# A change to a kernel

A Trainium2 kernel in Tile. Each change is traced through the code before it is run; then its result is given, and at the end why.

## The inputs

From the reference program:

~~~python
D_MODEL = 1024
BATCH = 1
SEQ = 128
DEPTH = 1
DEC_BATCH = 1
DEC_SEQ = 1024
PAST_LEN = 128
GRID_W = 64
HEAD_DIM = 64
N_HEADS_A = 8
N_KV_A = 2
N_HEADS_B = 8
N_KV_B = 2
WIDTH_A = N_HEADS_A * HEAD_DIM
WIDTH_B = N_HEADS_B * HEAD_DIM
MIX_WIDTH = WIDTH_A + WIDTH_B
KV_W_A = N_KV_A * HEAD_DIM
KV_W_B = N_KV_B * HEAD_DIM
SPLIT_SIZES = (WIDTH_A, KV_W_A, KV_W_A, WIDTH_A, WIDTH_B, KV_W_B, KV_W_B, WIDTH_B)
SPLIT_IDX = tuple(int(v) for v in np.cumsum(SPLIT_SIZES)[:-1])
IN_WIDTH = int(sum(SPLIT_SIZES))
Q_BLOCK = 128
WINDOW = 128
ROPE_THETA = 10000.0
EPS = 1e-6
NEG_INF = -1e30
kernel_name = "hybrid_parallel_gqa_window_diffusion_step"
_drawn_inputs = setup_inputs
def setup_inputs(seed: int = 0) -> dict:
    key = jax.random.key(seed)
    ks = jax.random.split(key, 20)
    f32 = jnp.float32
    nrm = lambda k, shape, s: jax.random.normal(k, shape, f32) * s
    return {
        "x_prompt": nrm(ks[0], (BATCH, SEQ, D_MODEL), 1.0),
        "x_sample": nrm(ks[1], (DEC_BATCH, DEC_SEQ, D_MODEL), 1.0),
        "cache_k_a": nrm(ks[2], (DEC_BATCH, DEPTH, PAST_LEN, N_KV_A, HEAD_DIM), 1.0),
        "cache_v_a": nrm(ks[3], (DEC_BATCH, DEPTH, PAST_LEN, N_KV_A, HEAD_DIM), 1.0),
        "cache_k_b": nrm(ks[4], (DEC_BATCH, DEPTH, PAST_LEN, N_KV_B, HEAD_DIM), 1.0),
        "cache_v_b": nrm(ks[5], (DEC_BATCH, DEPTH, PAST_LEN, N_KV_B, HEAD_DIM), 1.0),
        "c": nrm(ks[6], (DEC_BATCH, D_MODEL), 1.0),
        "c_ctx": nrm(ks[7], (D_MODEL,), 1.0),
        "w_mod": nrm(ks[8], (DEPTH, D_MODEL, 3 * D_MODEL), 0.02),
        "b_mod": nrm(ks[9], (DEPTH, 3 * D_MODEL), 0.02),
        "norm_gain": 1.0 + nrm(ks[10], (DEPTH, D_MODEL), 0.02),
        "w_in": nrm(ks[11], (DEPTH, D_MODEL, IN_WIDTH), D_MODEL ** -0.5),
        "qn_a": 1.0 + nrm(ks[12], (DEPTH, HEAD_DIM), 0.02),
        "kn_a": 1.0 + nrm(ks[13], (DEPTH, HEAD_DIM), 0.02),
        "qn_b": 1.0 + nrm(ks[14], (DEPTH, HEAD_DIM), 0.02),
        "kn_b": 1.0 + nrm(ks[15], (DEPTH, HEAD_DIM), 0.02),
        "sink_b": nrm(ks[16], (DEPTH, N_HEADS_B), 0.5),
        "w_out": nrm(ks[17], (DEPTH, MIX_WIDTH, D_MODEL), MIX_WIDTH ** -0.5),
    }
def setup_inputs(seed=0):
    import zlib
    import numpy as np
    out = dict(_drawn_inputs(seed))
    spreads = {}
    factors = {'cache_k_a': 8.0,
     'cache_v_a': 8.0,
     'cache_k_b': 7.668,
     'cache_v_b': 6.31,
     'norm_gain': 3.059,
     'qn_a': 8.0,
     'kn_a': 2.791,
     'qn_b': 8.0,
     'kn_b': 3.039,
     'sink_b': 8.0}
    for name, (base, spread) in spreads.items():
        noise = np.random.default_rng([zlib.crc32(name.encode()), seed]).standard_normal(out[name].shape)
        drawn = base * np.exp(spread * noise) if base else spread * noise
        out[name] = __import__('jax').numpy.asarray(drawn.astype(out[name].dtype))
    for name, factor in factors.items():
        out[name] = (out[name] * factor).astype(out[name].dtype)
    return out
~~~

## The kernel

This version passes the check below. Parts that the changes do not touch are left out, as marked.

~~~python
from contextlib import ExitStack
import numpy as np
import concourse.bass as bass
import concourse.tile as tile
from concourse import mybir
from concourse._compat import with_exitstack
F32 = mybir.dt.float32
F32R = mybir.dt.float32r
BF16 = mybir.dt.bfloat16
AF = mybir.ActivationFunctionType
ALU = mybir.AluOpType
AX = mybir.AxisListType
PSUM = bass.MemoryType.PSUM
DRAM = bass.MemoryType.DRAM
P = 128
D = 1024
KT = D // P
HD = 64
NT = 9
TOK = NT * P
NL = 8
GRID_W = 64
THETA = 10000.0
EPS = 1e-6
NEG = -1e30
CQ = {0: 0, 1: 1280}
# ... lines 27 to 33 stand in the diff
SPLIT_LAG = 2
# ... lines 35 to 46 stand in the diff
        e = ins.engine
        if engines is not None and e not in engines:
            continue
        if e in last:
            tc.add_manual_dep(ins, last[e].name,
                              mybir.DependencyInfo(mybir.DependencyClass.NoSync, mybir.DependencyReason.DATA),
# ... lines 53 to 66 stand in the diff
    gate_row = dram.tile([2, D], F32, name="gate_row")
    agenda = {}
    now = [0]
    def later(n, f):
        agenda.setdefault(now[0] + n, []).append(f)
    def tick():
        now[0] += 1
        for f in agenda.pop(now[0], ()):
            f()
    ps = ctx.enter_context(tc.tile_pool(name="ps", bufs=1, space=PSUM))
    BANKS = {"A": 2, "B": 2, "C": 2, "D": 1, "E": 1}
    turn = {"mm": 0, "tr": 0}
    startup, mm_tags = [True], ["BCCAAB"]
    def bank(tag, name):
        return ps.tile([P, 512], F32, tag=tag, name=name, bufs=BANKS[tag])
    def bank_mm(name):
        turn["mm"] += 1
        return bank(mm_tags[0][turn["mm"] % len(mm_tags[0])], name)
    def bank_tr(name):
        turn["tr"] += 1
        return bank("CDCE"[turn["tr"] % 4] if startup[0] else "DE"[turn["tr"] % 2], name)
    cst = ctx.enter_context(tc.tile_pool(name="cst", bufs=1))
    ident_r = cst.tile([P, P], F32R, name="ident_r")
    ident_b = cst.tile([P, P], BF16, name="ident_b")
    maskt = cst.tile([P, 2, P], BF16, name="maskt")
    sink = cst.tile([P, 8], F32, name="sink")
    nsink = cst.tile([P, 8], F32, name="nsink")
    mhalf = cst.tile([P, 8], F32, name="mhalf")
    nc.vector.memset(mhalf, -0.5)
# ... lines 96 to 102 stand in the diff
    p1 = ExitStack()
    hp = p1.enter_context(tc.tile_pool(name="hT", bufs=1))
    h_hi = hp.tile([P, KT, TOK], F32R, name="h_hi")
    h_lo = hp.tile([P, KT, TOK], F32R, name="h_lo")
    gain4 = hp.tile([P, 4, HD], F32, name="gain4")
    gsw4 = hp.tile([P, 4, HD], F32, name="gsw4")
    a_mod = hp.tile([P, KT, 2], F32, name="a_mod")
    b_col = hp.tile([P, KT, 2], F32, name="b_col")
    silc = hp.tile([P, 16], F32, name="silc")
# ... lines 112 to 114 left out
    class Weights:
        def __init__(self, cols, tag):
            self.pools = [(wrp, WRAW)] * KT
            self.cols, self.tag, self.hi, self.lo, self.raw = cols, tag, [], [], []
        def load(self):
            k = len(self.raw)
            if k == KT:
                return
            pool, bufs = self.pools[k]
            raw = pool.tile([P, 512], F32, tag="raw", name=f"raw{self.tag}_{k}", bufs=bufs)
            o = 0
            for c0, n in self.cols:
                nc.sync.dma_start(raw[:, o : o + n], w_in[P * k : P * k + P, c0 : c0 + n])
                o += n
            self.raw.append(raw)
        def load_all(self):
            for _ in range(sum(n for _, n in set(self.pools))):
                self.load()
        def split(self):
            k = len(self.hi)
            h = wp.tile([P, 512], F32R, tag="whi", name=f"whi{self.tag}_{k}")
            l = wp.tile([P, 512], F32R, tag="wlo", name=f"wlo{self.tag}_{k}")
            nc.scalar.copy(h, self.raw[k])
            eng = nc.gpsimd if self.tag in POOL_LO and k % 2 else nc.vector
            eng.tensor_tensor(l, self.raw[k], h, op=ALU.subtract)
            self.hi.append(h)
            self.lo.append(l)
            self.load()
# ... lines 143 to 179 stand in the diff
        sil2 = silc.rearrange("p (c k) -> p k c", c=2)
        sil32 = st.tile([P, KT, 32], F32, name="sil32", bufs=1)
# ... lines 182 to 190 stand in the diff
            for k in range(KT):
                a = 32 * (k % 4)
                nc.tensor.matmul(pm[a : a + 32, 0:256], sil32[:, k, :], wm[j][:, k].rearrange("p s n -> p (s n)"),
                                 start=(k < 4), stop=(k >= 4), tile_position=(0, a))
            mrows[j] = st.tile([P, 256], F32, tag="mrows", name=f"mrows{j}")
            nc.scalar.copy(mrows[j], pm[:, 0:256])
        def modulate(j):
            pm = bank_tr(f"pm{j}")
            for s in range(2):
                nc.tensor.matmul(pm[:, 2 * s : 2 * s + 2], mrows[j][:, P * s : P * s + P], sel, start=True, stop=True)
            nc.vector.tensor_scalar(a_mod[:, j, :], pm[:, 0:2], bsc1[:, j : j + 1], colt[:, 16 + j : 17 + j],
# ... lines 202 to 222 stand in the diff
            nc.vector.tensor_scalar(hf[:, :w], px[:, :w], a_mod[:, j, cond : cond + 1],
# ... lines 224 to 265 stand in the diff
            nc.vector.tensor_scalar(gain4[:, i, :], gain4[:, i, :], 0.125, None, op0=ALU.mult)
        gv = gain4.rearrange("p a (b s f) -> p (a b) s f", s=2, f=16)
        gw = gsw4.rearrange("p a (b s f) -> p (a b) s f", s=2, f=16)
        nc.vector.tensor_copy(gw[:, :, 0, :], gv[:, :, 1, :])
        nc.vector.tensor_copy(gw[:, :, 1, :], gv[:, :, 0, :])
        nc.scalar.dma_start(sink, sink_b.to_broadcast([P, 8]))
        nc.vector.tensor_scalar(nsink, sink, -1.0, None, op0=ALU.mult)
        mt32 = st.tile([P, 2, P], F32, name="mt32", bufs=1)
        nc.scalar.dma_start(mt32, k_maskt)
        nc.gpsimd.tensor_copy(maskt, mt32)
        for i in range(2):
            nc.gpsimd.memset(m_nat[i].bitcast(F32), 0.0)
            nc.vector.tensor_scalar(kl_nat[i], xn[1][:, 0:260].rearrange("p (a b) -> p a b", a=4), 0.0, 1.0,
                                    op0=ALU.mult, op1=ALU.add)
    def rope_products(pool, qn, nh, tab_c, tab_s, t, name, bufs=2):
        cb = tab_c[:, t - 1, :].unsqueeze(1).to_broadcast([P, nh, HD])
        ra = pool.tile([P, nh, HD], F32, tag="ra", name=f"ra_{name}", bufs=bufs)
        nc.gpsimd.tensor_tensor(ra, qn, cb, op=ALU.mult)
        rb = pool.tile([P, nh, HD], F32, tag="rb", name=f"rb_{name}", bufs=bufs)
# ... lines 285 to 291 left out
    def rope_tables(pool, which, wait):
        out = []
        for n, src, g in (("tcos", k_cos, gain4), ("tsin", k_sin, gsw4)):
            tab = pool.tile([P, NL, HD], F32, name=f"{n}{which}", bufs=1)
            nc.sync.dma_start(tab, src)
            later(wait, lambda tab=tab, g=g: nc.vector.tensor_tensor(
                tab, tab, g[:, which, :].unsqueeze(1).to_broadcast([P, NL, HD]), op=ALU.mult))
            out.append(tab)
        return out
    beside = [0.0, 0.0, []]
    def block(out, mm, nxt, end):
        for half in range(2):
            tick()
            for k in range(4 * half, 4 * half + 4):
                mm(k)
                if end and k >= SPLIT_LAG:
                    nxt.split()
                beside[0] += beside[1]
                while beside[0] >= 1.0 and beside[2]:
                    beside[0] -= 1.0
                    beside[2].pop(0)()
        if end:
# ... lines 314 to 340 stand in the diff
            pqv = pq.rearrange("p (h d) -> p h d", d=HD)
            v = {}
            def squares():
                sq = qt.tile([P, 8, HD], F32, tag="sq", name=f"sq{nm}")
                nc.scalar.activation(sq, pqv, AF.Square)
                ss = qt.tile([P, 8], F32, tag="ss", name=f"ss{nm}")
                nc.vector.tensor_reduce(ss, sq, axis=AX.X, op=ALU.add)
                v["r"] = rsqrt_mean(qt, ss, HD, 8, nm)
            def scale():
                qn = qt.tile([P, 8, HD], F32, tag="qn", name=f"qn{nm}")
                nc.vector.tensor_tensor(qn, pqv, v["r"].unsqueeze(2).to_broadcast([P, 8, HD]), op=ALU.mult)
                v["qn"] = qn
                if t:
                    v["rot"] = rope_products(qt, qn, 8, *tabs[m], t, nm)
            def high():
                qf = qt.tile([P, 8, HD], F32, tag="qf", name=f"qf{nm}")
                if t:
                    nc.vector.tensor_tensor(qf, *v["rot"], op=ALU.add)
# ... lines 359 to 365 stand in the diff
                nc.vector.tensor_tensor(v["qs"][:, :, 1, :], v["qf"], v["qs"][:, :, 0, :], op=ALU.subtract)
            def turned():
                qo = qt.tile([P, 1024], F32R, tag="qo", name=f"qo{nm}")
                for g in range(2):
                    ptq = bank_tr(f"pt{nm}_{g}")
                    for h in range(4):
                        nc.tensor.transpose(ptq[:, P * h : P * h + P].bitcast(F32R),
# ... lines 373 to 386 stand in the diff
                    nxt.load_all()
                    if m == 0:
# ... lines 389 to 421 stand in the diff
    khb = kv.tile([P, 2, 12, P], F32R, name="khb")
    klb = kv.tile([65, 2, 9, P], F32R, name="klb")
    khp = kv.tile([P, 4, P], F32R, name="khp")
    klp = kv.tile([65, 4, P], F32R, name="klp")
    v_hi = kv.tile([P, 2, 20, 2, HD], F32R, name="v_hi")
    v_lo = kv.tile([P, 2, 20, HD], F32R, name="v_lo")
    POS = [0, 2, 3, 5, 6, 8, 9, 11]
    with tc.tile_pool(name="kt", bufs=2) as kt:
        W_GB.pools[WRAW : WRAW + 2] = [(kt, 2)] * 2
        sg_tile.append(lambda n: kt.tile([P, 4, 2, HD], F32R, tag="kh", name=n).rearrange(
            "p a b d -> p (a b d)").bitcast(F32))
        kc = kt.tile([P, 4, HD], F32, tag="kf", name="kc")
        vc = kt.tile([P, 4, HD], F32, tag="kf", name="vc").rearrange("p (m g) d -> p m g d", m=2)
        for m in range(2):
            for b in range(0, 20, 4):
                later(4 + b // 2 + m, lambda m=m, b=b: nc.gpsimd.tensor_scalar(
                    v_hi[:, m, b : b + 4, 1, :], gain4, 0.0, 1.0, op0=ALU.mult, op1=ALU.add))
# ... lines 439 to 441 left out
        tabs = []
        for n, src in (("kcos", k_cos), ("ksin", k_sin)):
            tabs.append(kt.tile([P, NL, HD], F32, name=n, bufs=1))
            nc.sync.dma_start(tabs[-1], src)
        def put_keys(kf, blk, idx, nm, n):
# ... lines 447 to 451 left out
            def low():
                nc.vector.tensor_tensor(kl_nat[idx % 2][:, :, 0:HD], kf, v["kh"][:, :, 0, :], op=ALU.subtract)
            def turned():
# ... lines 455 to 483 left out
        def key(pk, t, idx):
            nm = f"k{t}"
            pkv = pk.rearrange("p (m s g d) -> p m s g d", m=2, s=2, g=2)
            v = {}
            def squares():
                sq = kt.tile([P, 2, 2, HD], F32, tag="sq", name=f"sq{nm}", bufs=1)
                nc.scalar.activation(sq, pkv[:, :, 0], AF.Square)
                ss = kt.tile([P, 4], F32, tag="ss", name=f"ss{nm}")
# ... lines 492 to 499 left out
            def scale():
# ... lines 501 to 509 left out
            def final():
# ... lines 511 to 517 left out
                put_keys(kf, t if t else -1, idx, nm, 0)
                tick_now()
            for d, f in ((1, squares), (3, scale), (4, final)):
                later(d, f)
        def tick_now():
            for f in agenda.pop(now[0], ()):
                f()
        put_keys(kc, 0, 0, "c", 2)
        later(1, lambda: nc.scalar.copy(v_hi[:, :, 0:2, 0, :], vc))
        later(2, lambda: nc.vector.tensor_tensor(v_lo[:, :, 0:2, :], vc, v_hi[:, :, 0:2, 0, :], op=ALU.subtract))
        order = [0] + list(range(1, NT))
        for n, t in enumerate(order):
            if n == NT - 2:
                W_GB.load_all()
# ... lines 532 to 544 stand in the diff
        t, m, g = units[i]
        qt_ = qp.tile([P, 512], F32R, tag="qt", name=f"qt{i}", bufs=4)
        nc.sync.dma_start(qt_.bitcast(F32), q_dram[t][m][:, 512 * g : 512 * g + 512])
        qtile[i] = qt_
    def max_items(i):
        t, m, g = units[i]
        out = []
        def first():
            u_mx = qp.tile([P, 4, 3], F32, tag="mx", name=f"mx{i}")
            mxtile[i] = u_mx
        def item(h, b):
            if h == 0 and b == 0:
                first()
            mx = mxtile[i]
# ... lines 559 to 566 stand in the diff
            else:
                p0 = 0 if t == 1 else POS[t - 2]
                p1_ = 12 if t == NL else POS[t] + 1
# ... lines 570 to 576 stand in the diff
            nc.sync.dma_start(qb_[0:64, :].bitcast(F32), q_dram[t][m][0:64, 512 * g : 512 * g + 512])
            qbtile[i] = qb_
            mx = mxtile.pop(i)
            mn = m_nat[i % 2]
            ex = None
            if t > 0 and m == 0:
                m4 = qp.tile([P, 4], F32, tag="m4", name=f"m4{i}")
                nc.vector.tensor_reduce(m4, mx, axis=AX.X, op=ALU.max)
            else:
                m4 = mx[:, :, 0]
            if m == 0:
                nc.vector.tensor_scalar(mn[:, :, 0], m4, -1.0, None, op0=ALU.mult)
            else:
                hs = slice(4 * g, 4 * g + 4)
                nc.vector.scalar_tensor_tensor(mn[:, :, 0], m4, -1.0, nsink[:, hs], op0=ALU.mult, op1=ALU.min)
                ex = qp.tile([P, 4], F32, tag="ex", name=f"ex{i}")
                nc.vector.tensor_tensor(ex, mn[:, :, 0], sink[:, hs], op=ALU.add)
# ... lines 594 to 597 left out
            if m == 1:
                later(1, parts)
            later(TURN + m, transpose)
        def transpose():
            mn = m_nat[i % 2]
            pt = bank("E", f"ptm{i}")
# ... lines 604 to 612 stand in the diff
    mask32 = wrp.tile([P, 512], F32, tag="raw", name="mask32")
    nc.sync.dma_start(mask32, k_mask)
    later(2, lambda: nc.vector.tensor_copy(mask, mask32))
    for i in range(EARLY):
        u_load(i)
    beside[2] += [f for i in range(EARLY) for _, f in max_items(i)]
    beside[:2] = 0.0, (len(beside[2]) + 0.5) / 64
    for _ in gb:
# ... lines 621 to 627 left out
    w3 = ctx.enter_context(tc.tile_pool(name="w3", bufs=4, side="right"))
    wo = ctx.enter_context(tc.tile_pool(name="wo", bufs=1))
# ... lines 630 to 636 left out
    w2 = ctx.enter_context(tc.tile_pool(name="w2", bufs=2, side="right"))
    wo_hi = wo.tile([P, KT, D], F32R, name="wo_hi")
    wo_lo = wo.tile([P, KT, D], F32R, name="wo_lo")
    def load_wo(i):
        n, k = divmod(i, KT)
        cs = slice(512 * n, 512 * n + 512)
        raw = w2.tile([P, 512], F32, tag="yt", name=f"wraw{k}_{n}")
# ... lines 644 to 646 left out
    def blocks(t, m, g):
# ... lines 648 to 651 left out
        for b in range(9):
# ... lines 653 to 660 left out
            out.append((kh, kl, v_hi[:, m, j], v_lo[:, m, j, :], mi))
        return out
    sgl, pvb, og = {}, {}, {}
    nsl = [0]
    outq, held, rest = [], [0], [0.0]
    def load_gate(i):
        if i < NU:
            t, m, g = units[i]
# ... lines 669 to 675 stand in the diff
        s = bank("B", f"st{i}_{b}")
        nc.tensor.matmul(s, kh, qtile[i], start=True, stop=False)
        if mi is not None:
            nc.tensor.matmul(s, ident_b, maskt[:, mi, :].unsqueeze(1).to_broadcast([P, 4, P]),
                             start=False, stop=False)
        nc.tensor.matmul(s, kl, qbtile[i][0:65, :], start=False, stop=True)
        pe = w3.tile([P, 512], F32, tag="pe", name=f"pe{i}_{b}", bufs=2)
        nc.scalar.activation(pe, s, AF.Exp)
        ph = w3.tile([P, 512], F32R, tag="ph", name=f"ph{i}_{b}")
        nsl[0] += 1
        nc.scalar.copy(ph, pe)
        pl = w3.tile([P, 512], F32R, tag="pl", name=f"pl{i}_{b}")
        if nsl[0] % 4 == 0:
            later(1, lambda: nc.vector.tensor_tensor(pl, pe, ph, op=ALU.subtract))
# ... lines 690 to 692 left out
    def values(i, b, last, blk, ph, pl):
        t, m, g = units[i]
        _, _, vh, vl, _ = blk
# ... lines 696 to 711 left out
        def gated():
            rs = v["rs"]
            nc.vector.tensor_tensor(rs, rs, sgl.pop(i).rearrange("p h n -> p (h n)"), op=ALU.mult)
            load_gate(i + 2)
            of = w2.tile([P, 2, P], F32, tag="of", name=f"of{i}")
            pvv = pv[0:64, :].rearrange("p (c s n) -> p c s n", s=2, n=P)
            srv = rs.rearrange("p (c s n) -> p c s n", s=2, n=P)
            for s in range(2):
                nc.vector.tensor_tensor(of[64 * s : 64 * s + 64], pvv[:, :, s, :], srv[:, :, s, :], op=ALU.mult)
            v["of"] = of
        def parts():
            while held[0] == NOG:
                outq.pop(0)()
            held[0] += 1
            oh = ogp.tile([P, 2, P], F32R, tag="ogh", name=f"ogh{i}")
            ol = ogp.tile([P, 2, P], F32R, tag="ogl", name=f"ogl{i}")
            nc.scalar.copy(oh, v["of"])
            og.setdefault(t, []).append((oh, ol))
            later(1, lambda: nc.vector.tensor_tensor(ol, v["of"], oh, op=ALU.subtract))
# ... lines 731 to 744 stand in the diff
                nc.sync.dma_start(yt[n], x_tile[t][:, cs])
                gt[n] = gate[:, cs]
                if t == 0:
                    gt[n] = w3.tile([P, 512], F32, tag="pe", name=f"gt{n}", bufs=2)
                    nc.sync.dma_start(gt[n], gate_row[1:2, cs].to_broadcast([P, 512]))
            oh, ol = (a[:, k % 2, :] for a in og[t][k // 2])
            a, w = ((oh, wo_hi), (oh, wo_lo), (ol, wo_hi))[p]
            nc.tensor.matmul(po[n], a, w[:, k, cs], start=(k == 0 and p == 0), stop=(k == KT - 1 and p == 2))
# ... lines 753 to 759 stand in the diff
        if last:
            return [lambda n=n, k=k, p=p: mm(n, k, p)
                    for ks in ((0, 1, 2, 3, 4, 5), (6, 7)) for n in range(2) for k in ks for p in range(3)]
        return [lambda n=n, k=k, p=p: mm(n, k, p) for n in range(2) for k in range(KT) for p in range(3)]
    slots, start = [], []
    for i in range(NU):
# ... lines 766 to 772 stand in the diff
    for i in range(NU - 1, EARLY - 1, -1):
        at = start[i] - LEAD
        for cost, f in reversed(max_items(i)):
            at = min(at, free) - cost * MAXRATE
            free = at
            plan.append((i, at, f))
    plan.reverse()
    first, seen = 0, set()
    for n, (i, at, f) in enumerate(plan):
        ends = n + 1 == len(plan) or plan[n + 1][0] != i
        load_from = start[i - 3] - 1 if i >= 4 else 0
        done_from = max(start[i - 3] - 1, (start[i - 4] + LAG + 1) * units[i - 4][1]) if i >= 4 else 0
        lo = done_from if f.__name__ == "finish" else load_from
        first = max(first, int(at), lo, 0)
        if i not in seen:
            seen.add(i)
# ... lines 789 to 792 left out
    credit, live = 0.0, []
# ... lines 794 to 818 left out
def _consts():
    f = np.float32
    inv = (f(THETA) ** (-np.arange(16, dtype=f) / f(16))).astype(f)
    tok = np.arange(NL * P)
    row = (tok // GRID_W).astype(f)
    col = (tok % GRID_W).astype(f)
    ar, ac = row[:, None] * inv[None, :], col[:, None] * inv[None, :]
    ang = np.concatenate([ar, ar, ac, ac], axis=-1).astype(np.float64)
    sign = np.concatenate([-np.ones(16), np.ones(16)] * 2)
    lay = lambda a: np.ascontiguousarray(a.astype(f).reshape(NL, P, HD).transpose(1, 0, 2))
    i = np.arange(P)
    q, k = i[:, None], i[None, :]
    prev = np.where(k >= q, 0.0, NEG).astype(f)
    nxt = np.where(k <= q, 0.0, NEG).astype(f)
    z = np.zeros((P, 2 * P), f)
    return {
        "k_ident": np.eye(P, dtype=f),
        "k_cos": lay(np.cos(ang)),
        "k_sin": lay(np.sin(ang) * sign),
# ... lines 838 to 845 stand in the diff
    import concourse.bacc as _bacc
    import concourse.tile as _tile
    from concourse import mybir as _mybir
# ... lines 849 to 854 stand in the diff
        a = _np.ascontiguousarray(a)
        arrays[f"in_{name}_dram"] = a
        args.append(nc.dram_tensor(f"in_{name}_dram", a.shape, _mybir.dt.from_np(a.dtype), kind="ExternalInput").ap())
    for i, (shape, dtype) in enumerate(_OUTS):
        dt = _mybir.dt.from_np(_np.dtype(dtype))
        args.append(nc.dram_tensor(f"out_{i}_dram", shape, dt, kind="ExternalOutput").ap())
    with _tile.TileContext(nc) as tc:
        hybrid_step(tc, *args)
    r = _run(nc, [arrays], core_ids=[0])
    return tuple(r.results[0][f"out_{i}_dram"] for i in range(len(_OUTS)))
~~~

## The check

Each version is built for the chip and then run in the instruction-level simulator with its race detector on. The run must end, and the outputs must be finite and agree with the reference within bounds. A version can fail by a data race, a semaphore race, a deadlock, NaN or inf, wrong values, a read of memory that it has not written, or a refusal by the build. The simulator fills memory that was never written with NaN and refuses most reads of bytes that still belong to an earlier tile. Tile gives a tile its slot at its first write; tiles of one tag take their slots in the order in which the code first writes them, while other ready work may be reordered; a deadlock over slots is found when the kernel is built.

## Change 1, to the kernel above

~~~diff
--- before.py
+++ after.py
@@ -27,7 +27,7 @@
 CG = {0: 768, 1: 2048}
 CKV = {0: 512, 1: 1792}
 WRAW = 3
-ORDER = [1, 2, 3, 4, 5, 6, 7, 8, 0]
+PROMPT_AT = 32
 LAG = 3
 LEAD = 5
 EARLY = 4
@@ -35,12 +35,20 @@
 WO_RATE = 2.5
 TURN = 2
 PAUSE = 4.0
+QUERY_AT = ((0, 2, 3, 4, 6), (0, 2, 3, 4, 6))
+PAD = 3
+X_FROM = 0
+PROJ_SPLIT = 2
+SECOND = 4
+QS = 4
 MAXRATE = 1.35
 LOADLEAD = 5
 OUTRATE = 2.2
-PADRATE = 5
-POOL_LO = ("ga", "kv", "gb")
-NOG = 6
+PADRATE = 3
+POOL_LO = ("ga2", "kv", "gb")
+NOG = 7
+def place(t):
+    return (t - 1) % NT
 def in_order(tc, engines=None):
     last = {}
     for ins in tc.nc.cur_bb.bb.instructions:
@@ -53,14 +61,14 @@
                               reason="in_order")
         last[e] = ins
 @with_exitstack
-def hybrid_step(ctx, tc, x_prompt, x_sample, cache_k_a, cache_v_a, cache_k_b, cache_v_b, c, c_ctx,
-                w_mod, b_mod, norm_gain, w_in, qn_a, kn_a, qn_b, kn_b, sink_b, w_out,
+def hybrid_step(ctx, tc, x_prompt, x_sample, cache_k_a, cache_v_a, cache_k_b, cache_v_b,
+                cols, w_mod_ss, w_mod_g, b_mod, w_in, qn_a, kn_a, qn_b, kn_b, sink_b, w_out,
                 k_ident, k_cos, k_sin, k_mask, k_maskt,
                 y_prompt, y_sample, new_k_a, new_v_a, new_k_b, new_v_b):
     nc = tc.nc
     x_tile = [x_prompt[0]] + [x_sample[0, P * i : P * i + P, :] for i in range(NL)]
     y_tile = [y_prompt[0]] + [y_sample[0, P * i : P * i + P, :] for i in range(NL)]
-    w_mod, w_in, w_out = w_mod[0], w_in[0], w_out[0]
+    w_in, w_out = w_in[0], w_out[0]
     dram = ctx.enter_context(tc.tile_pool(name="dram", bufs=1, space=DRAM))
     q_dram = [[dram.tile([P, 1024], F32, name=f"qd{t}_{m}") for m in range(2)] for t in range(NT)]
     g_dram = dram.tile([16 * HD, TOK], F32, name="gd")
@@ -96,7 +104,7 @@
     m_nat = [cst.tile([P, 4, 34], F32R, name=f"m_nat{i}") for i in range(2)]
     def rsqrt_mean(pool, ss, n, width, name):
         ms = pool.tile([P, width], F32, tag="ms", name=f"ms_{name}")
-        nc.gpsimd.tensor_scalar(ms, ss, 1.0 / n, EPS, op0=ALU.mult, op1=ALU.add)
+        nc.vector.tensor_scalar(ms, ss, 1.0 / n, EPS, op0=ALU.mult, op1=ALU.add)
         r = pool.tile([P, width], F32, tag="rs", name=f"rs_{name}")
         nc.gpsimd.tensor_tensor(r, ms, mhalf[:, :width], op=ALU.pow)
         return r
@@ -143,37 +151,37 @@
     W_QA = Weights([(CQ[0], 512)], "qa")
     W_QB = Weights([(CQ[1], 512)], "qb")
     W_GA = Weights([(CG[0], 512)], "ga")
+    W_GA2 = Weights([(CG[0], 512)], "ga2")
     W_KV = Weights([(CKV[0], 256), (CKV[1], 256)], "kv")
     W_GB = Weights([(CG[1], 512)], "gb")
     def project(out, w, t, k):
-        tok = slice(P * t, P * t + P)
+        tok = slice(P * place(t), P * place(t) + P)
         nc.tensor.matmul(out, h_hi[:, k, tok], w.hi[k], start=(k == 0), stop=False)
         nc.tensor.matmul(out, h_hi[:, k, tok], w.lo[k], start=False, stop=False)
         nc.tensor.matmul(out, h_lo[:, k, tok], w.hi[k], start=False, stop=(k == KT - 1))
+    def gate_products(out, w, ch, ts, k):
+        cs = slice(P * ch, P * ch + P)
+        nc.tensor.matmul(out, w.hi[k][:, cs], h_hi[:, k, ts], start=(k == 0), stop=False)
+        nc.tensor.matmul(out, w.lo[k][:, cs], h_hi[:, k, ts], start=False, stop=False)
+        nc.tensor.matmul(out, w.hi[k][:, cs], h_lo[:, k, ts], start=False, stop=(k == KT - 1))
     FIRST = [1, 2, 3, 4]
-    first_ps = {}
     with tc.tile_pool(name="st", bufs=2, side="right") as st:
         ident = st.tile([P, P], F32, name="ident", bufs=1)
         nc.sync.dma_start(ident, k_ident)
         nc.vector.tensor_copy(ident_r, ident)
         nc.vector.tensor_copy(ident_b, ident)
-        cstack = st.tile([48, P], F32, name="cstack", bufs=1)
-        nc.scalar.dma_start(cstack[0:8, :], c.rearrange("a (k p) -> (a k) p", p=P))
-        nc.scalar.dma_start(cstack[8:16, :], c_ctx.rearrange("(k p) -> k p", p=P))
-        nc.scalar.dma_start(cstack[16:24, :], norm_gain.rearrange("a (k p) -> (a k) p", p=P))
-        nc.scalar.dma_start(cstack[24:48, :], b_mod.rearrange("a (k p) -> (a k) p", p=P))
+        colt = st.tile([P, 48], F32, name="colt", bufs=1)
+        nc.sync.dma_start(colt, cols)
+        def group_sum(out, eye):
+            nc.vector.tensor_tensor(out, eye[:, 0:2], eye[:, 32:34], op=ALU.add)
+            for a in (64, 96):
+                nc.vector.tensor_tensor(out, out, eye[:, a : a + 2], op=ALU.add)
         wm = []
         def load_wm(j):
             w = st.tile([P, KT, 2, P], F32, tag="wm", name=f"wm{j}", bufs=3)
-            for s, c0 in ((0, D), (1, 0)):
-                nc.sync.dma_start(
-                    w[:, :, s, :], w_mod[:, c0 + P * j : c0 + P * j + P].rearrange("(k p) n -> p k n", p=P))
+            nc.sync.dma_start(w, w_mod_ss[j])
             wm.append(w)
         load_wm(0)
-        ptc = bank_tr("ptc")
-        nc.tensor.transpose(ptc[:, 0:48], cstack, ident[0:48, 0:48])
-        colt = st.tile([P, 48], F32, name="colt", bufs=1)
-        nc.vector.tensor_copy(colt, ptc[:, 0:48])
         nc.scalar.activation(silc, colt[:, 0:16], AF.Silu)
         bsc1 = st.tile([P, 8], F32, name="bsc1", bufs=1)
         nc.vector.tensor_scalar(bsc1, colt[:, 32:40], 1.0, None, op0=ALU.add)
@@ -182,9 +190,7 @@
         nc.gpsimd.memset(sil32, 0.0)
         nc.vector.tensor_copy(sil32[:, :, 0:2], sil2)
         sel = st.tile([P, 2], F32, name="sel", bufs=1)
-        nc.vector.tensor_tensor(sel, ident[:, 0:2], ident[:, 32:34], op=ALU.add)
-        for a in (64, 96):
-            nc.vector.tensor_tensor(sel, sel, ident[:, a : a + 2], op=ALU.add)
+        group_sum(sel, ident)
         mrows = {}
         def modulate_rows(j):
             pm = bank_tr(f"pmr{j}")
@@ -202,21 +208,22 @@
                                     op0=ALU.add, op1=ALU.mult)
             nc.vector.tensor_scalar(b_col[:, j, :], pm[:, 2:4], colt[:, 24 + j : 25 + j], None, op0=ALU.add)
         xn = {}
+        def load_x(t):
+            xn[t] = st.tile([P, D], F32, name=f"xn{t}", bufs=1)
+            nc.sync.dma_start(xn[t], x_tile[t])
         def norm(t):
-            xm = st.tile([P, D], F32, name=f"xn{t}", bufs=1)
-            nc.sync.dma_start(xm, x_tile[t])
+            xm = xn[t]
             sq = st.tile([P, D], BF16, tag="sq", name=f"sq{t}", bufs=1)
             ss = st.tile([P, 1], F32, tag="ss", name=f"ss{t}")
             nc.scalar.activation(sq, xm, AF.Square, accum_out=ss)
             r = rsqrt_mean(st, ss, D, 1, f"x{t}")
             nc.vector.tensor_scalar(xm, xm, r, None, op0=ALU.mult)
-            xn[t] = xm
         def transposed(j, t0, n, cond):
             px = bank_tr(f"px{j}_{t0}")
             for i in range(n):
                 nc.tensor.transpose(px[:, P * i : P * i + P], xn[t0 + i][:, P * j : P * j + P], ident)
             w = P * n
-            dst = slice(P * t0, P * t0 + w)
+            dst = slice(P * place(t0), P * place(t0) + w)
             nc.scalar.activation(h_hi[:, j, dst], px[:, :w], AF.Identity,
                                  scale=a_mod[:, j, cond : cond + 1], bias=b_col[:, j, cond : cond + 1])
             hf = st.tile([P, 512], F32, tag="hf", name=f"hf{j}_{t0}", bufs=3)
@@ -224,42 +231,62 @@
                                     b_col[:, j, cond : cond + 1], op0=ALU.mult, op1=ALU.add)
             nc.gpsimd.tensor_tensor(h_lo[:, j, dst], hf[:, :w], h_hi[:, j, dst], op=ALU.subtract)
         for t in FIRST:
-            norm(t)
+            load_x(t)
+        W_GA.load()
         load_wm(1)
-        W_QA.load()
+        W_GA.load()
         load_wm(2)
-        W_QA.load()
         modulate_rows(0)
         modulate(0)
-        modulate_rows(1)
+        for t in FIRST:
+            norm(t)
         rest = [t for t in list(range(1, NT)) + [0] if t not in FIRST]
         second = [x for j in range(KT) for x in ((j, 5, 4, 0), (j, 0, 1, 1))]
-        for t in FIRST:
-            first_ps[t] = bank("AABB"[t - 1], f"pq0_{t}")
+        first_ps = [bank("AABB"[ch], f"pg0_{ch}_f") for ch in range(4)]
+        def first_gates(ch, k):
+            gate_products(first_ps[ch], W_GA, ch, slice(0, 512), k)
         for j in range(KT):
-            W_QA.split()
+            W_GA.split()
             transposed(j, 1, 4, 0)
             if j + 3 < KT:
                 load_wm(j + 3)
-            if j < 5:
-                norm(rest[j])
+            if X_FROM <= j < X_FROM + 5:
+                load_x(rest[j - X_FROM])
+            if X_FROM < j <= X_FROM + 5:
+                norm(rest[j - X_FROM - 1])
             if j:
-                for t in FIRST[0:2]:
-                    project(first_ps[t], W_QA, t, j - 1)
+                for ch in range(PROJ_SPLIT):
+                    first_gates(ch, j - 1)
+            if j == 0:
+                modulate_rows(1)
             if j + 1 < KT:
                 modulate(j + 1)
             if j + 2 < KT:
                 modulate_rows(j + 2)
             if j:
-                for t in FIRST[2:4]:
-                    project(first_ps[t], W_QA, t, j - 1)
-            if j >= 5:
-                for _ in range(4):
+                for ch in range(PROJ_SPLIT, 4):
+                    first_gates(ch, j - 1)
+            if j >= KT - 2:
+                raw = st.tile([P, KT, 2, P], F32, tag="wm", name=f"raw_qa{j}", bufs=3).rearrange(
+                    "p (k a) s n -> p k (a s n)", a=2)
+                k0 = 4 * (j - KT + 2)
+                c0, n = W_QA.cols[0]
+                nc.sync.dma_start(
+                    raw, w_in[P * k0 : P * k0 + 512, c0 : c0 + n].rearrange("(k p) n -> p k n", p=P))
+                W_QA.raw += [raw[:, k] for k in range(4)]
+            if j > X_FROM + 4:
+                for _ in range(SECOND):
                     transposed(*second.pop(0))
-        for t in FIRST:
-            project(first_ps[t], W_QA, t, KT - 1)
+        while len(second) > 4:
             transposed(*second.pop(0))
+        for ch in range(4):
+            first_gates(ch, KT - 1)
+            W_QA.split()
+            if second:
+                transposed(*second.pop(0))
         startup[0] = False
+        while len(W_QA.hi) < KT:
+            W_QA.split()
         for i, g in enumerate((qn_a, kn_a, qn_b, kn_b)):
             nc.scalar.dma_start(gain4[:, i, :], g.to_broadcast([P, HD]))
         for i in (0, 2):
@@ -314,27 +341,21 @@
             for k in range(SPLIT_LAG):
                 nxt.split()
     sg_tile = []
-    def gates(w, m, nxt):
-        for ch in range(4):
-            cs = slice(P * ch, P * ch + P)
-            for b in range(3):
-                ts = slice(384 * b, 384 * b + 384)
-                pg = bank_mm(f"pg{m}_{ch}_{b}")[:, 0:384]
-                def mm(k):
-                    nc.tensor.matmul(pg, w.hi[k][:, cs], h_hi[:, k, ts], start=(k == 0), stop=False)
-                    nc.tensor.matmul(pg, w.hi[k][:, cs], h_lo[:, k, ts], start=False, stop=False)
-                    nc.tensor.matmul(pg, w.lo[k][:, cs], h_hi[:, k, ts], start=False, stop=(k == KT - 1))
-                block(pg, mm, nxt, nxt and ch == 3 and b == 2)
-                def store(pg=pg, ch=ch, b=b, ts=ts):
-                    queue = (nc.scalar, nc.sync)[m]
-                    sg = sg_tile[-1](f"sg{m}_{ch}_{b}")[:, 0:384]
-                    nc.scalar.activation(sg, pg, AF.Silu)
-                    r0 = 512 * m + P * ch
-                    queue.dma_start(g_dram[r0 : r0 + P, ts], sg)
-                later(1, store)
-                yield
+    def put_gates(pg, m, ch, ts):
+        n = ts.stop - ts.start
+        sg = sg_tile[-1](f"sg{m}_{ch}_{ts.start}")[:, 0:n]
+        nc.scalar.activation(sg, pg, AF.Silu)
+        r0 = 512 * m + P * ch
+        (nc.scalar, nc.sync)[m].dma_start(g_dram[r0 : r0 + P, ts], sg)
+    def gates(w, m, nxt, t0, n):
+        pieces = [(ch, slice(a, a + n)) for ch in range(4) for a in range(t0, TOK, n)]
+        for ch, ts in pieces:
+            pg = bank_mm(f"pg{m}_{ch}_{ts.start}")[:, 0:n]
+            block(pg, lambda k: gate_products(pg, w, ch, ts, k), nxt, nxt and (ch, ts) == pieces[-1])
+            later(1, lambda pg=pg, ch=ch, ts=ts: put_gates(pg, m, ch, ts))
+            yield
     with tc.tile_pool(name="qt", bufs=2, side="right") as qt:
-        for w in (W_QB, W_GA, W_KV):
+        for w in (W_QB, W_GA2, W_KV):
             w.pools = [(qt, KT)] * KT
         def query(pq, m, t, tabs, n=1):
             nm = f"q{m}_{t}"
@@ -359,7 +380,7 @@
                 else:
                     nc.vector.tensor_tensor(
                         qf, v["qn"], gain4[:, 2 * m, :].unsqueeze(1).to_broadcast([P, 8, HD]), op=ALU.mult)
-                qs = qt.tile([P, 8, 2, HD], F32R, tag="qs", name=f"qs{nm}", bufs=4)
+                qs = qt.tile([P, 8, 2, HD], F32R, tag="qs", name=f"qs{nm}", bufs=QS)
                 nc.scalar.copy(qs[:, :, 0, :], qf)
                 v["qf"], v["qs"] = qf, qs
             def low():
@@ -373,14 +394,16 @@
                                             v["qs"][:, 4 * g + h].rearrange("p a d -> p (a d)"), ident_r)
                     nc.scalar.copy(qo[:, 512 * g : 512 * g + 512], ptq)
                 nc.scalar.dma_start(q_dram[t][m], qo.bitcast(F32))
-            for d, f in ((0, squares), (2, scale), (3, high), (4, low), (5, turned)):
+            for d, f in zip(QUERY_AT[m], (squares, scale, high, low, turned)):
                 later(n + d, f)
+        sg_tile.append(
+            lambda n: qt.tile([P, 8, HD], F32, tag="qf", name=n).rearrange("p h d -> p (h d)"))
+        for ch in range(4):
+            later(1 + ch, lambda ch=ch: put_gates(first_ps[ch], 0, ch, slice(0, 512)))
         tabs = {0: rope_tables(qt, 0, 2)}
-        for i, t in enumerate(FIRST):
-            query(first_ps[t], 0, t, tabs, (1, 2, 4, 6)[i])
         for m in range(2):
-            w, nxt = ((W_QA, W_QB), (W_QB, W_GA))[m]
-            ts = rest if m == 0 else list(range(1, NT)) + [0]
+            w, nxt = ((W_QA, W_QB), (W_QB, W_GA2))[m]
+            ts = list(range(1, NT)) + [0]
             for t in ts:
                 pq = bank_mm(f"pq{m}_{t}")
                 if t == ts[-2]:
@@ -389,33 +412,48 @@
                         tabs[1] = rope_tables(qt, 2, 2)
                 block(pq, lambda k: project(pq, w, t, k), nxt, t == ts[-1])
                 query(pq, m, t, tabs)
-        ones = qt.tile([P, P], F32, name="ones", bufs=1)
-        nc.gpsimd.memset(ones, 1.0)
-        bg = qt.tile([P, D], F32, name="bg", bufs=1)
-        nc.sync.dma_start(bg, b_mod[:, 2 * D :].to_broadcast([P, D]))
-        gacc = [qt.tile([P, D], F32, name=f"gacc{i}", bufs=1) for i in range(2)]
-        sg_tile.append(
-            lambda n: qt.tile([P, 8, HD], F32, tag="qf", name=n).rearrange("p h d -> p (h d)"))
-        for i, _ in enumerate(gates(W_GA, 0, W_KV)):
-            if i < KT:
-                wg = qt.tile([P, D], F32, tag="wg", name=f"wg{i}")
-                nc.sync.dma_start(wg, w_mod[P * i : P * i + P, 2 * D :])
-                for a in range(2):
-                    s = silc[:, 8 * a + i : 8 * a + i + 1]
-                    if i == 0:
-                        nc.vector.tensor_scalar(gacc[a], wg, s, None, op0=ALU.mult)
-                    else:
-                        nc.vector.scalar_tensor_tensor(gacc[a], wg, s, gacc[a], op0=ALU.mult, op1=ALU.add)
-            if i == 9:
+        sil32 = qt.tile([P, KT, 32], F32, name="sil32g", bufs=1)
+        nc.gpsimd.memset(sil32, 0.0)
+        nc.vector.tensor_copy(sil32[:, :, 0:2], silc.rearrange("p (c k) -> p k c", c=2))
+        sel = qt.tile([P, 2], F32, name="selg", bufs=1)
+        group_sum(sel, ident_r.bitcast(F32))
+        flat = lambda tag, name: qt.tile([P, 8, HD], F32, tag=tag, name=name).rearrange("p h d -> p (h d)")
+        grow, gout, bg, pgate, wg = [], [], [], [], []
+        def gate_rows(b):
+            for n in range(2):
+                cs = slice(512 * n, 512 * n + 512)
+                if b == 0:
+                    pgate.append(bank("DE"[n], f"pgate{n}"))
+                for i in range(4):
+                    nc.tensor.matmul(pgate[n][32 * i : 32 * i + 32], sil32[:, 4 * b + i, :], wg[b][:, i, cs],
+                                     start=(b == 0), stop=(b == 1), tile_position=(0, 32 * i))
+                if b:
+                    grow.append(flat("qn", f"grow{n}"))
+                    gout.append(flat("ra", f"gout{n}")[0:2])
+                    later(1, lambda n=n: nc.scalar.copy(grow[n], pgate[n]))
+                    later(2, lambda n=n: gate_sum(n))
+        def gate_sum(n):
+            pgs = bank_tr(f"pgs{n}")
+            nc.tensor.matmul(pgs[0:2], sel, grow[n], start=True, stop=True)
+            nc.vector.tensor_tensor(gout[n], pgs[0:2], bg[n], op=ALU.add)
+            nc.sync.dma_start(gate_row[:, 512 * n : 512 * n + 512], gout[n])
+        def load_wg(b):
+            wg.append(qt.tile([P, 4, D], F32, tag="wg", name=f"wg{b}", bufs=1))
+            nc.sync.dma_start(wg[b], w_mod_g[512 * b : 512 * b + 512, :].rearrange("(k p) n -> p k n", p=P))
+        for i, _ in enumerate(gates(W_GA2, 0, W_KV, 512, 320)):
+            if i == 0:
+                load_wg(0)
+            if i == 3:
+                gate_rows(0)
+                load_wg(1)
                 W_KV.load_all()
-            if i == 10:
-                for a in range(2):
-                    for n in range(2):
-                        cs = slice(512 * n, 512 * n + 512)
-                        pg = bank_tr(f"pgate{a}_{n}")
-                        nc.tensor.matmul(pg, ones, gacc[a][:, cs], start=True, stop=True)
-                        nc.vector.tensor_tensor(gacc[a][:, cs], pg, bg[:, cs], op=ALU.add)
-                    later(2, lambda a=a: nc.scalar.dma_start(gate_row[a : a + 1, :], gacc[a][0:1, :]))
+            if i == 4:
+                for n in range(2):
+                    c0 = 2 * D + 512 * n
+                    bg.append(flat("rb", f"bg{n}")[0:2])
+                    nc.sync.dma_start(bg[n], b_mod[:, c0 : c0 + 512].to_broadcast([2, 512]))
+            if i == 6:
+                gate_rows(1)
     kv = ctx.enter_context(tc.tile_pool(name="kv", bufs=1, side="right"))
     kha = kv.tile([P, 2, 9, P], F32R, name="kha")
     kla = kv.tile([65, 2, 9, P], F32R, name="kla")
@@ -532,13 +570,14 @@
             pk = bank_mm(f"pk{t}")
             block(pk, lambda k: project(pk, W_KV, t, k), W_GB, n == NT - 1)
             key(pk, t, n + 1)
-        gb = gates(W_GB, 1, None)
+        gb = gates(W_GB, 1, None, 0, 384)
         later(1, lambda: sg_tile.append(lambda n: wrp.tile([P, 512], F32, tag="raw", name=n)))
         mm_tags[0] = "BC"
         for _ in range(4):
             next(gb)
     qp = ctx.enter_context(tc.tile_pool(name="qp", bufs=3, side="right"))
-    units = [(t, m, g) for t in ORDER for m in range(2) for g in range(2)]
+    units = [(t, m, g) for t in range(1, NT) for m in range(2) for g in range(2)]
+    units[PROMPT_AT:PROMPT_AT] = [(0, m, g) for m in range(2) for g in range(2)]
     NU = len(units)
     qtile, qbtile, mxtile = {}, {}, {}
     def u_load(i):
@@ -559,8 +598,10 @@
             lhs = qtile[i][:, P * h : P * h + P]
             pm = bank("A", f"pmx{i}_{h}_{b}")
             if t == 0:
-                nc.tensor.matmul(pm[:, 0:P], lhs, khp[:, 2 * m + g, :], start=True, stop=True)
-                nc.vector.tensor_reduce(mx[:, h, 0:1], pm[:, 0:P], axis=AX.X, op=ALU.max)
+                for h in range(4):
+                    hs = slice(P * h, P * h + P)
+                    nc.tensor.matmul(pm[:, hs], qtile[i][:, hs], khp[:, 2 * m + g, :], start=True, stop=True)
+                nc.vector.tensor_reduce(mx[:, :, 0], pm.rearrange("p (h n) -> p h n", h=4), axis=AX.X, op=ALU.max)
             elif m == 0:
                 nc.tensor.matmul(pm[:, 0:384], lhs, kha[:, g, 3 * b : 3 * b + 3, :], start=True, stop=True)
                 nc.vector.tensor_reduce(mx[:, h, b : b + 1], pm[:, 0:384], axis=AX.X, op=ALU.max)
@@ -570,7 +611,7 @@
                 n = P * (p1_ - p0)
                 m0 = P if t == 1 else 0
                 nc.tensor.matmul(pm[:, 0:n], lhs, khb[:, g, p0:p1_, :], start=True, stop=True)
-                nc.vector.tensor_tensor_reduce(pm[:, 0:n], pm[:, 0:n], mask[:, m0 : m0 + n], 1.0, 0.0,
+                nc.vector.tensor_tensor_reduce(pm[:, 0:n], pm[:, 0:n], mask[:, m0 : m0 + n], 1.0, -3.0e38,
                                                op0=ALU.add, op1=ALU.max, accum_out=mx[:, h, 0:1])
         def finish():
             qb_ = qp.tile([98, 512], F32R, tag="qb", name=f"qb{i}", bufs=4)
@@ -604,9 +645,9 @@
             for h in range(4):
                 nc.tensor.transpose(pt[0:34, P * h : P * h + P].bitcast(F32R), mn[:, h, :], ident_r)
             nc.scalar.copy(qbtile[i][64:98, :], pt[0:34, :])
-        for h in range(4):
+        for h in range(4 if t else 1):
             for b in range(3 if (t > 0 and m == 0) else 1):
-                out.append((0.5 if t else 0.2, lambda h=h, b=b: item(h, b)))
+                out.append((0.5, lambda h=h, b=b: item(h, b)))
         out.append((0.0, finish))
         return out
     mask = qp.tile([P, 512], BF16, name="mask", bufs=1)
@@ -669,7 +710,7 @@
             sgl[i] = w2.tile([64, 4, P], F32, tag="sgl", name=f"sgl{i}")
             h0 = HD * (8 * m + 4 * g)
             nc.sync.dma_start(
-                sgl[i], g_dram[h0 : h0 + 4 * HD, P * t : P * t + P].rearrange("(h d) n -> d h n", d=HD))
+                sgl[i], g_dram[h0 : h0 + 4 * HD, P * place(t) : P * place(t) + P].rearrange("(h d) n -> d h n", d=HD))
     def scores(i, b, blk):
         t, m, g = units[i]
         kh, kl, _, _, mi = blk
@@ -731,14 +772,14 @@
         later(1, inverse)
         later(3, gated)
         later(4, parts)
-        if i % 4 == 3:
+        if (m, g) == (1, 1):
             later(6, lambda: outq.extend(out_items(t)))
     def out_items(t):
-        last = t == ORDER[-1]
+        last = t == units[-1][0]
         po, yt, gt = {}, {}, {}
         def mm(n, k, p):
             if k == 0 and p == 0:
-                po[n] = bank("A" if last and n else "D", f"po{t}_{n}")
+                po[n] = bank("A" if n and t in (units[-1][0], units[-5][0]) else "D", f"po{t}_{n}")
             cs = slice(512 * n, 512 * n + 512)
             if k == 4 and p == 0:
                 yt[n] = w2.tile([P, 512], F32, tag="yt", name=f"yt{t}_{n}")
@@ -753,7 +794,7 @@
             if n == 1 and k % 2 == 1 and p == 2:
                 held[0] -= 1
             if k == KT - 1 and p == 2:
-                rest[0] = PAUSE
+                rest[0] = PAUSE if t != units[-5][0] else 0.0
                 nc.vector.tensor_tensor(po[n], po[n], gt[n], op=ALU.mult)
                 nc.vector.tensor_tensor(yt[n], po[n], yt[n], op=ALU.add)
                 nc.sync.dma_start(y_tile[t][:, cs], yt[n])
@@ -766,7 +807,7 @@
         start.append(len(slots))
         bl = blocks(*units[i])
         slots += [(i, b, b == len(bl) - 1, blk) for b, blk in enumerate(bl)]
-        slots += [None] * (3 - len(bl))
+        slots += [None] * (PAD - len(bl))
     due = {}
     plan = []
     free = float(len(slots))
@@ -838,8 +879,13 @@
         "k_mask": np.concatenate([prev, z, nxt], axis=1),
         "k_maskt": np.ascontiguousarray(np.stack([prev.T, nxt.T], axis=1)),
     }
-_INS = ["x_prompt", "x_sample", "cache_k_a", "cache_v_a", "cache_k_b", "cache_v_b", "c", "c_ctx", "w_mod", "b_mod",
-        "norm_gain", "w_in", "qn_a", "kn_a", "qn_b", "kn_b", "sink_b", "w_out"]
+def _layout(c, c_ctx, norm_gain, b_mod, w_mod):
+    cols = np.concatenate([a.reshape(-1, P) for a in (c, c_ctx, norm_gain, b_mod)]).T
+    w = w_mod[0].reshape(KT, P, 3, KT, P)
+    ss = np.stack([w[:, :, 1], w[:, :, 0]], axis=2).transpose(3, 1, 0, 2, 4)
+    return {"cols": cols, "w_mod_ss": ss, "w_mod_g": w_mod[0][:, 2 * D :]}
+_INS = ["x_prompt", "x_sample", "cache_k_a", "cache_v_a", "cache_k_b", "cache_v_b", "cols", "w_mod_ss", "w_mod_g",
+        "b_mod", "w_in", "qn_a", "kn_a", "qn_b", "kn_b", "sink_b", "w_out"]
 _OUTS = [((1, 128, 1024), "float32"), ((1, 1024, 1024), "float32")] + [((1, 1, 128, 2, 64), "float32")] * 4
 def kernel(**inputs):
     import numpy as _np
@@ -849,6 +895,7 @@
     from concourse.bass_utils import run_bass_kernel_spmd as _run
     nc = _bacc.Bacc("TRN2", target_bir_lowering=False, num_devices=1)
     arrays, args = {}, []
+    inputs.update(_layout(**{name: _np.asarray(inputs[name]) for name in ("c", "c_ctx", "norm_gain", "b_mod", "w_mod")}))
     given = {name: inputs[name] for name in _INS}
     given.update(_consts())
     for name, a in given.items():
~~~

### Trace

1. Hunks in order.
- Constants: `ORDER` goes; `PROMPT_AT`, `QUERY_AT`, `PAD`, `NOG = 7`, `place` arrive.
- Signature: `cols`, `w_mod_ss`, `w_mod_g` replace `c`, `c_ctx`, `norm_gain`, `w_mod`.
- `rsqrt_mean`: `ms` moves to Vector.
- Weights: `W_GA2`; `project` and `transposed` index tokens by `place`; `gate_products` is new.
- Startup: `colt` comes by DMA; `load_x` is split from `norm`; banks A, A, B, B hold gate products instead of queries; `W_QA` raws use tag `wm`.
- `put_gates` is new and `gates` takes (t0, n).
- `qt` phase: nine queries per m; the gate vector is built in banks D and E, with tags `qn`, `ra`, `rb`, `wg`.
- Units: prompt max uses one bank for four heads; reduce start becomes -3.0e38.
- Output: bank A for one more tile; `rest`; `PAD`.
- Host: `_layout`, `_INS`.

2. Host layout. `w_mod[0].reshape(KT, P, 3, KT, P)` has axes k, p, part, j, n. Parts 1 and 0 are stacked as s, giving k, p, s, j, n; `transpose(3, 1, 0, 2, 4)` gives j, p, k, s, n. `w_mod_ss[j]` is [128, 8, 2, 128], the shape of `w`, with s=0 at column D as before. `cols` has 8+8+8+24 = 48 rows, transposed to [128, 48]: c 0-7, c_ctx 8-15, gain 16-23, b_mod 24-47. The reads `colt[:, 16 + j : 17 + j]`, `24 + j` and `32:40` match. `_INS` matches the signature name by name, and `_consts` follows `w_out`.

3. Are token positions consistent? `place(1)=0`, `place(5)=4`, `place(8)=7`, `place(0)=8`. `transposed(j,1,4,0)` writes columns 0-511, (j,5,4,0) writes 512-1023, (j,0,1,1) writes 1024-1151. `project` reads by `place`. Gates go to `g_dram` in the same column order, and `load_gate` reads `P * place(t)`. The printed readers agree.

4. Startup, by trip. `rest` is [5,6,7,8,0]. j=0: `load_x(5)`. j=1: `load_x(6)`, `norm(5)`. j=4: `load_x(0)`. j=5: `norm(0)`, then four pops of `second`. Trips 5, 6 and 7 pop 12 of 16; the `while` pops none; the `ch` loop pops the last four. The first pops need `xn` 5 to 8 and 0, all normalised by then. `modulate(j + 1)` needs `mrows`: row 1 is made at j=0 before `modulate(1)`, row 2 right after it. With two slots of `mrows`, row 2 waits for row 0, already read by `modulate(0)`.

5. First gate banks. `first_gates(ch, k)` takes k=0..6 in trips 1..7 and k=7 afterwards: start at k=0, stop at k=7, one 512-column bank each. During this time `bank_tr` uses only C, D, E. No other `start` touches these banks, so the Trainium skill's PSUM page warning that a second `first_mm` clears another group's bits does not apply.

6. Does the `wm` rotation close? Tiles in order: wm0..wm7, raw_qa6, raw_qa7, three slots. raw_qa6 is ninth and needs wm5, last read by `modulate_rows(5)` at j=3. raw_qa7 needs wm6, read at j=4. `"p (k a) s n -> p k (a s n)"` gives four rows of 512; k0 is 0 then 4. All eight `W_QA.raw` exist before the first `W_QA.split`, whose `load` returns at `k == KT`. All eight splits are inside `st`. The depth of `whi`/`wlo` is left out; with eight slots, W_QA split k needs W_GA hi[k], last read at trip k + 1 for k below 7, and split 7 follows the last first-gate product. The printed order has no cycle.

7. Are the first banks read before reuse? `put_gates` runs at ticks 1, 2, 3, 4. `bank_mm` gives C, C, A, A, B, B. The third block writes A from tick 5, after all four reads. `sg_tile` has its `qf` lambda appended first; n=512 fits.

8. Queries. Squares, scale, high, low, turned run 1, 3, 4, 5, 7 ticks after a block. One block takes two ticks, so `qs` spans at most about two queries against four slots. The rope table product runs at tick 2; the first scale runs at tick 5. The m=0 and m=1 passes both cover nine tiles.

9. Second part of gate A: `range(512, 1152, 320)` is 512 and 832, ending at 1152. Eight pieces, i=0..7. With the first 512 columns every column is covered. `W_GA2` is split in the last m=1 block; `W_KV.load_all` at i=3 follows those raw reads; `W_KV` splits in piece 7. Total blocks before KV are 9+9+8 = 26, as before (5+9+12), so the rotation continues alike.

10. Can `pgate` collide with `bank_tr`? Let N be the tick after the last query. Its `turned` runs at N+7, in piece 3. `gate_rows(0)` runs after piece 3, at N+8. No printed D or E user but `gate_rows(1)`, on the same `pgate` tiles, follows until copies at N+15 and `gate_sum` at N+16, both in piece 7. `gate_sum` needs D or E after those copies: satisfied, and inside `qt`.

11. Is the gate accumulation right? b=0 starts quadrants i=0..3, b=1 adds to each. The Trainium skill's PSUM page states that clearing covers only the bank × quadrants written, so starting quadrant 1 leaves quadrant 0. Rows 32i and 32i+1 hold the two conditions; `sel` sums p%32 = 0 or 1. `ident_r.bitcast(F32)` holds exact ones and zeros. `pgate` is written on all 128 partitions before `grow` copies it. `gout` rows 0:2 are written before DMA; `bg` is loaded at i=4. Row 1 is c_ctx, what t=0 reads.

12. `wg` has one slot: `load_wg(1)` follows `gate_rows(0)`, the final reader of wg0. Space: `qt` loses ones 512, bg 4096, gacc 8192, wg 8192 = 20992 bytes and gains 1024+8+16384 = 17416. It shrinks.

13. The late `put_gates` of piece 7 runs at the first KV tick, where `sg_tile[-1]` is the `kh` lambda, 512 fp32 wide; 320 fits.

14. Prompt max: four matmuls into distinct 128-column ranges, each start and stop, data kept (only bits clear). The reduction [P,4,128] to `mx[:, :, 0]` is [P,4], exactly what `m4` reads. One item per unit calls `first()`. With -3.0e38 as initial value of a max, `accum_out` is the real row maximum; then `min(-m4, nsink)` includes the sink. It is finite in fp32.

15. Units: the slice at 32 appends the prompt to 32 sample units, the old order. `units[-5][0]` is 8, so t=8 takes A for n=1. Are max items still wanting A? start[35] = start[32]+9, less LEAD 5 is start[32]+4, while t=8 items are queued at least six ticks after unit 31 ends, and n=1 follows 24 items of n=0. A has two slots, so even t=8 and t=0 holding one each fits.

16. `NOG` 7: `held` rises once per unit, falls four times per tile; raising the limit only delays forced pops. The `ogp` allocation is left out; if it follows `NOG`, growth is 2048 bytes, and the phase total cannot be formed from printed lines.

17. No printed fault remains. The riskiest new access is `pgate` holding D and E across pieces 4 to 6, closed by `turned` ending at N+7 and the copies at `later(1)` before `gate_sum`. The residual risk is space for the deeper `ogp`. The forecast is a pass.

Verdict before the run: it passes the check (chance of passing: 82 in 100).

### Result

The version passed the check.

## Why change 1 passed

A near version deadlocked:

~~~text
DeadlockException: Deadlock detected!
Tile wg1_2076 (needed by I-2077, InstDMACopy from kernel.py::437) is waiting for a slot of tag 'wg' of pool 'qt' (bufs=1); all of that tag's slots are held by wg0_1944.
Tile rb_q1_8_1891 (needed by I-1892, InstTensorTensor from kernel.py::308) is waiting for a slot of tag 'rb' of pool 'qt' (bufs=2); all of that tag's slots are held by bg0_1881, bg1_1883.
If the tiles on a line above must be live at the same time, raise bufs= for their tag or give some of them another tag.
  line 898, in kernel: with _tile.TileContext(nc) as tc:
~~~

From that version to this one (the hunks that bear on the fault; 3 others are left out):

~~~diff
--- before.py
+++ after.py
@@ -412,7 +420,4 @@
         flat = lambda tag, name: qt.tile([P, 8, HD], F32, tag=tag, name=name).rearrange("p h d -> p (h d)")
         grow, gout, bg, pgate, wg = [], [], [], [], []
-        for n in range(2):
-            bg.append(flat("rb", f"bg{n}")[0:2])
-            nc.sync.dma_start(bg[n], b_mod[:, 2 * D + 512 * n : 2 * D + 512 * n + 512].to_broadcast([2, 512]))
         def gate_rows(b):
             for n in range(2):
@@ -443,4 +448,9 @@
                 load_wg(1)
                 W_KV.load_all()
+            if i == 4:
+                for n in range(2):
+                    c0 = 2 * D + 512 * n
+                    bg.append(flat("rb", f"bg{n}")[0:2])
+                    nc.sync.dma_start(bg[n], b_mod[:, c0 : c0 + 512].to_broadcast([2, 512]))
             if i == 6:
                 gate_rows(1)
~~~

The easiest place to break is the borrowed tag `rb`, two slots of pool `qt`. A query's rope product takes an `rb` tile in `scale`, three ticks after its block. Query (m=1, t=8) is followed by the two-tick t=0 block, so with N the tick at which the queries end, its `scale` runs at N+1, inside gate piece 0.

The near version wrote `bg0` and `bg1` at N, before the gate loop. Both stay live until `gate_sum`, which comes after `gate_rows(1)`. `rb_q1_8` then needs a slot held by tiles whose readers come later in the code: the message's "held by bg0_1881, bg1_1883". The `wg1` line is likely a consequence: `wg0`'s readers in `gate_rows(0)` stand behind the stalled query's transposes.

Here `if i == 4:` creates both at N+10. The last `rb` product, at N+1, is read by `high` at N+2, and t=0 uses no rope, so no later tile in `qt` asks for `rb`. `wg` still has `bufs=1`; `gate_rows(0)` precedes `load_wg(1)` and nothing stalls it.

The rule comes from the message and the stated Tile behaviour: a slot is given at first write, in code order, and held until the tile's last access, read or write, is done.

On a chip. No chip run of this version is shown, and a pass in the simulator leaves that open.

The trace in hindsight. The pass was forecast on the weight, bank and token checks, chiefly steps 6, 9 and 10, whose tick counts recount correctly (`turned` N+7, `gate_rows(0)` N+8, `gate_sum` N+16). The slot risk that the near run exposes was not examined: step 11 says only "`bg` is loaded at i=4" and never counts the two `rb` slots against the pending query. Step 12 handles the `wg` slot but not what could stall its reader. Step 17 therefore ranks `pgate` as riskiest without weighing `rb`. The open doubt about space for the deeper `ogp` (steps 16 and 17, resting on a left-out allocation) is settled by the pass, as is the left-out `whi`/`wlo` depth in step 6.

To carry over. When a new long-lived tile borrows a rotating tag, list the deferred `later` callbacks that still take that tag after its first write, and check that the new tile's readers do not stand behind them.
